# Row pitch of the SBUF activation buffers (normed input, mixer output, gated y, FFN hidden, attention output) widened by four elements

A Trainium2 kernel in raw Bass, reviewed for correctness before it was run.

## The reference

~~~python
import math
import jax, jax.numpy as jnp
from jax import lax
import numpy as np
D_MODEL = 1024
BATCH = 1
SEQ = 512
DEPTH = 2
N_MIXERS = 2
N_SSM_LAYERS = (DEPTH + 1) // 2
N_ATTN_LAYERS = DEPTH // 2
SSM_EXPAND = 2
D_INNER = SSM_EXPAND * D_MODEL
SSM_HEAD_DIM = 64
SSM_HEADS = D_INNER // SSM_HEAD_DIM
SSM_GROUPS = 8
SSM_STATE = 128
SSM_CONV = 4
SSM_CHUNK = 128
SSM_CONV_DIM = D_INNER + 2 * SSM_GROUPS * SSM_STATE
SSM_IN_DIM = 2 * D_INNER + 2 * SSM_GROUPS * SSM_STATE + SSM_HEADS
ATTN_HEAD_DIM = 64
ATTN_HEADS = D_MODEL // (2 * ATTN_HEAD_DIM)
ATTN_V_DIM = 2 * ATTN_HEAD_DIM
Q_BLOCK = 128
D_FF = 2816
FFN_CONV = 3
RMS_EPS = 1e-6
kernel_name = "hybrid_ssd_diffattn_convffn"
def rmsnorm(x, g):
    xf = x.astype(jnp.float32)
    y = xf * lax.rsqrt(jnp.mean(xf * xf, axis=-1, keepdims=True) + RMS_EPS)
    return (y * g.astype(jnp.float32)).astype(x.dtype)
def causal_dwconv(x, w, b):
    k_w = w.shape[0]
    s = x.shape[1]
    xp = jnp.pad(x, ((0, 0), (k_w - 1, 0), (0, 0)))
    y = xp[:, 0:s] * w[0]
    for k in range(1, k_w):
        y = y + xp[:, k:k + s] * w[k]
    return y + b
def ssd_chunked(xh, dA, Bm, Cm):
    b, s, h, p = xh.shape
    g, n = Bm.shape[2], Bm.shape[3]
    r = h // g
    l = SSM_CHUNK
    c = s // l
    x = xh.reshape(b, c, l, g, r, p)
    A = dA.reshape(b, c, l, g, r).transpose(0, 1, 3, 4, 2)
    Bc = Bm.reshape(b, c, l, g, n)
    Cc = Cm.reshape(b, c, l, g, n)
    A_cs = jnp.cumsum(A, axis=-1)
    causal = jnp.tril(jnp.ones((l, l), dtype=bool))
    seg = A_cs[..., :, None] - A_cs[..., None, :]
    L = jnp.exp(jnp.where(causal, seg, -jnp.inf))
    CB = jnp.einsum('bclgn,bcsgn->bcgls', Cc, Bc)
    y_diag = jnp.einsum('bcgls,bcgrls,bcsgrp->bclgrp', CB, L, x)
    decay = jnp.exp(A_cs[..., -1:] - A_cs)
    states = jnp.einsum('bcsgn,bcgrs,bcsgrp->bcgrpn', Bc, decay, x)
    chunk_decay = jnp.exp(A_cs[..., -1])
    def step(carry, inp):
        st, dec = inp
        return carry * dec[..., None, None] + st, carry
    init = jnp.zeros_like(states[:, 0])
    _, prev = lax.scan(step, init, (states.transpose(1, 0, 2, 3, 4, 5),
                                    chunk_decay.transpose(1, 0, 2, 3)))
    prev = prev.transpose(1, 0, 2, 3, 4, 5)
    y_off = jnp.einsum('bclgn,bcgrpn,bcgrl->bclgrp', Cc, prev, jnp.exp(A_cs))
    return (y_diag + y_off).reshape(b, s, h, p)
def mamba2_mixer(u, w_in, conv_w, conv_b, dt_bias, A_log, D_skip, norm_g, w_out):
    b, s, _ = u.shape
    f32 = jnp.float32
    proj = jnp.einsum('bsd,de->bse', u, w_in)
    z, xBC, dt = jnp.split(proj, [D_INNER, D_INNER + SSM_CONV_DIM], axis=-1)
    xBC = jax.nn.silu(causal_dwconv(xBC, conv_w, conv_b))
    xs, Bm, Cm = jnp.split(xBC, [D_INNER, D_INNER + SSM_GROUPS * SSM_STATE], axis=-1)
    xs = xs.reshape(b, s, SSM_HEADS, SSM_HEAD_DIM).astype(f32)
    Bm = Bm.reshape(b, s, SSM_GROUPS, SSM_STATE).astype(f32)
    Cm = Cm.reshape(b, s, SSM_GROUPS, SSM_STATE).astype(f32)
    dt = jax.nn.softplus(dt.astype(f32) + dt_bias.astype(f32))
    A = -jnp.exp(A_log.astype(f32))
    y = ssd_chunked(xs * dt[..., None], dt * A, Bm, Cm)
    y = y + xs * D_skip.astype(f32)[:, None]
    y = y.reshape(b, s, D_INNER) * jax.nn.silu(z.astype(f32))
    yg = y.reshape(b, s, SSM_GROUPS, D_INNER // SSM_GROUPS)
    yg = yg * lax.rsqrt(jnp.mean(yg * yg, axis=-1, keepdims=True) + RMS_EPS)
    y = yg.reshape(b, s, D_INNER) * norm_g.astype(f32)
    return jnp.einsum('bse,ed->bsd', y.astype(u.dtype), w_out)
def alibi_slopes(h):
    return jnp.exp2(-8.0 * jnp.arange(1, h + 1, dtype=jnp.float32) / h)
def diff_attention(u, w_qkv, lq1, lk1, lq2, lk2, subln_g, w_out, lambda_init):
    b, s, _ = u.shape
    f32 = jnp.float32
    H, dh = ATTN_HEADS, ATTN_HEAD_DIM
    qkv = jnp.einsum('bsd,de->bse', u, w_qkv)
    q, k, v = jnp.split(qkv, 3, axis=-1)
    q = q.reshape(b, s, H, 2, dh)
    k = k.reshape(b, s, H, 2, dh)
    v = v.reshape(b, s, H, ATTN_V_DIM)
    lam = (jnp.exp(jnp.sum(lq1.astype(f32) * lk1.astype(f32)))
           - jnp.exp(jnp.sum(lq2.astype(f32) * lk2.astype(f32))) + lambda_init)
    scale = dh ** -0.5
    slopes = alibi_slopes(H)
    kpos = jnp.arange(s)
    n_blk = s // Q_BLOCK
    def block(i):
        start = i * Q_BLOCK
        qb = lax.dynamic_slice_in_dim(q, start, Q_BLOCK, axis=1)
        sc = jnp.einsum('bqhtd,bkhtd->bhtqk', qb, k).astype(f32) * scale
        qpos = start + jnp.arange(Q_BLOCK)
        dist = (qpos[:, None] - kpos[None, :]).astype(f32)
        bias = -slopes[:, None, None, None] * dist
        sc = jnp.where(dist >= 0, sc + bias, -jnp.inf)
        pr = jax.nn.softmax(sc, axis=-1)
        a = pr[:, :, 0] - lam * pr[:, :, 1]
        return jnp.einsum('bhqk,bkhe->bqhe', a.astype(v.dtype), v)
    out = lax.map(block, jnp.arange(n_blk))
    out = out.transpose(1, 0, 2, 3, 4).reshape(b, s, H, ATTN_V_DIM)
    out = rmsnorm(out, subln_g) * (1.0 - lambda_init)
    return jnp.einsum('bse,ed->bsd', out.reshape(b, s, H * ATTN_V_DIM), w_out)
def conv_ffn(u, w_up, conv_w, conv_b, w_down):
    h = jnp.einsum('bsd,df->bsf', u, w_up)
    h = causal_dwconv(h, conv_w, conv_b)
    gate, up = jnp.split(h, 2, axis=-1)
    return jnp.einsum('bsf,fd->bsd', jax.nn.silu(gate) * up, w_down)
def setup_inputs(seed: int = 0) -> dict:
    key = jax.random.key(seed)
    ks = jax.random.split(key, 24)
    f32 = jnp.float32
    def nrm(k, shape, scale):
        return jax.random.normal(k, shape, f32) * scale
    NS, NA = N_SSM_LAYERS, N_ATTN_LAYERS
    dt0 = jnp.exp(jax.random.uniform(ks[4], (NS, SSM_HEADS), f32, math.log(1e-3), math.log(1e-1)))
    return {
        "x": nrm(ks[0], (BATCH, SEQ, D_MODEL), 1.0),
        "ssm_w_in": nrm(ks[1], (NS, D_MODEL, SSM_IN_DIM), D_MODEL ** -0.5),
        "ssm_conv_w": nrm(ks[2], (NS, SSM_CONV, SSM_CONV_DIM), SSM_CONV ** -0.5),
        "ssm_conv_b": nrm(ks[3], (NS, SSM_CONV_DIM), 0.02),
        "ssm_dt_bias": dt0 + jnp.log(-jnp.expm1(-dt0)),
        "ssm_A_log": jnp.log(jax.random.uniform(ks[5], (NS, SSM_HEADS), f32, 1.0, 16.0)),
        "ssm_D": 1.0 + nrm(ks[6], (NS, SSM_HEADS), 0.1),
        "ssm_norm_g": 1.0 + nrm(ks[7], (NS, D_INNER), 0.1),
        "ssm_w_out": nrm(ks[8], (NS, D_INNER, D_MODEL), D_INNER ** -0.5),
        "attn_w_qkv": nrm(ks[9], (NA, D_MODEL, 3 * D_MODEL), D_MODEL ** -0.5),
        "attn_lambda_q1": nrm(ks[10], (NA, ATTN_HEAD_DIM), 0.1),
        "attn_lambda_k1": nrm(ks[11], (NA, ATTN_HEAD_DIM), 0.1),
        "attn_lambda_q2": nrm(ks[12], (NA, ATTN_HEAD_DIM), 0.1),
        "attn_lambda_k2": nrm(ks[13], (NA, ATTN_HEAD_DIM), 0.1),
        "attn_subln_g": 1.0 + nrm(ks[14], (NA, ATTN_V_DIM), 0.1),
        "attn_w_out": nrm(ks[15], (NA, D_MODEL, D_MODEL), D_MODEL ** -0.5),
        "norm_mix_pre": 1.0 + nrm(ks[16], (DEPTH, D_MODEL), 0.1),
        "norm_mix_post": 1.0 + nrm(ks[17], (DEPTH, D_MODEL), 0.1),
        "norm_ffn_pre": 1.0 + nrm(ks[18], (DEPTH, D_MODEL), 0.1),
        "norm_ffn_post": 1.0 + nrm(ks[19], (DEPTH, D_MODEL), 0.1),
        "ffn_w_up": nrm(ks[20], (DEPTH, D_MODEL, 2 * D_FF), D_MODEL ** -0.5),
        "ffn_conv_w": nrm(ks[21], (DEPTH, FFN_CONV, 2 * D_FF), FFN_CONV ** -0.5),
        "ffn_conv_b": nrm(ks[22], (DEPTH, 2 * D_FF), 0.02),
        "ffn_w_down": nrm(ks[23], (DEPTH, D_FF, D_MODEL), D_FF ** -0.5),
    }
def reference(x, ssm_w_in, ssm_conv_w, ssm_conv_b, ssm_dt_bias, ssm_A_log, ssm_D, ssm_norm_g,
              ssm_w_out, attn_w_qkv, attn_lambda_q1, attn_lambda_k1, attn_lambda_q2,
              attn_lambda_k2, attn_subln_g, attn_w_out, norm_mix_pre, norm_mix_post,
              norm_ffn_pre, norm_ffn_post, ffn_w_up, ffn_conv_w, ffn_conv_b, ffn_w_down):
    for i in range(DEPTH):
        j = i // N_MIXERS
        hn = rmsnorm(x, norm_mix_pre[i])
        if i % N_MIXERS == 0:
            m = mamba2_mixer(hn, ssm_w_in[j], ssm_conv_w[j], ssm_conv_b[j], ssm_dt_bias[j],
                             ssm_A_log[j], ssm_D[j], ssm_norm_g[j], ssm_w_out[j])
        else:
            lambda_init = 0.8 - 0.6 * math.exp(-0.3 * i)
            m = diff_attention(hn, attn_w_qkv[j], attn_lambda_q1[j], attn_lambda_k1[j],
                               attn_lambda_q2[j], attn_lambda_k2[j], attn_subln_g[j],
                               attn_w_out[j], lambda_init)
        x = x + rmsnorm(m, norm_mix_post[i])
        hn = rmsnorm(x, norm_ffn_pre[i])
        f = conv_ffn(hn, ffn_w_up[i], ffn_conv_w[i], ffn_conv_b[i], ffn_w_down[i])
        x = x + rmsnorm(f, norm_ffn_post[i])
    return x
_drawn_inputs = setup_inputs
def setup_inputs(seed=0):
    import zlib
    import numpy as np
    out = dict(_drawn_inputs(seed))
    spreads = {}
    factors = {}
    for name, (base, spread) in spreads.items():
        noise = np.random.default_rng([zlib.crc32(name.encode()), seed]).standard_normal(out[name].shape)
        drawn = base * np.exp(spread * noise) if base else spread * noise
        out[name] = __import__('jax').numpy.asarray(drawn.astype(out[name].dtype))
    for name, factor in factors.items():
        out[name] = (out[name] * factor).astype(out[name].dtype)
    return out
~~~

## The kernel before

This version passed the check below.

Parts that the change does not touch are left out, as marked.

~~~python
import math
from contextlib import ExitStack, contextmanager
import numpy as np
import concourse.bass as bass
from concourse import mybir
F32 = mybir.dt.float32
F32R = mybir.dt.float32r
ALU = mybir.AluOpType
ACT = mybir.ActivationFunctionType
AX = mybir.AxisListType
P = 128
S = 512
NB = S // P
D = 1024
KC = D // P
DI = 2 * D
YC = DI // P
NG, HG, HD = 8, 4, 64
HS = NG * HG
SSM_T, FFN_T = 4, 3
NH, DH = 8, 64
DFF = 2816
FC = DFF // P
HU = FC // 2
UW = HU * P
EPS = 1e-6
LAMBDA_INIT = 0.8 - 0.6 * math.exp(-0.3 * 1)
MASKED = -1e30
NORM0 = 0
SSM0 = NORM0 + 8 * KC
SSMW = 4 * (SSM_T + 1) + 4
FFN0 = SSM0 + NG * SSMW
FFNW = 2 * (FFN_T + 1)
SUBLN = FFN0 + 2 * FC * FFNW
DTB = SUBLN + 1
ALOG = DTB + 1
NPAR = ALOG + 1
class Phase:
    def __init__(self, units, chunks, width, kind, prev):
        self.units, self.chunks, self.width, self.kind, self.prev = units, chunks, width, kind, prev
        self.U0 = prev.U0 + prev.units if prev else 0
        self.Q0 = prev.Q0 + prev.chunks if prev else 0
        self.before = {"in": 0, "out": 0}
        if prev:
            self.before = dict(prev.before)
            self.before[prev.kind] += prev.chunks
def phases():
    made, prev = [], None
    for units, chunks, width, kind in (
            (1 + 6 * NG, 1 + 6 * NG, KC * P, "in"), (2 * KC, KC, KC * P, "out"),
            (2 * FC, 2 * FC, KC * P, "in"), (2 * KC, KC, UW, "out"),
            (3 * NH, 3 * NH, KC * P, "in"), (KC, KC, KC * P, "out"),
            (2 * FC, 2 * FC, KC * P, "in"), (2 * KC, KC, UW, "out")):
        prev = Phase(units, chunks, width, kind, prev)
        made.append(prev)
    return made
class Chain:
    def __init__(self, sem):
        self.sem, self.n, self.dyn = sem, 0, 0
    def __call__(self, ins):
        ins.then_inc(self.sem, 1)
        self.n += 1
    def value(self):
        return self.n + self.dyn
    @contextmanager
    def loop(self, i, start, trips, per):
        first = self.n
        self.dyn = (i - start) * per
        yield
        assert self.n - first == per, (self.n - first, per)
        self.dyn = 0
        self.n = first + per * trips
def trunk(nc, x_in, w_mix, w_sout, w_up0, w_dn0, w_qkv, w_aout, w_up1, w_dn1, params, lam_in, out):
    ctx = ExitStack()
    with ctx:
        MIX, SOUT, UP0, DN0, QKV, AOUT, UP1, DN1 = PH = phases()
        dram_of = dict(zip(PH, (w_mix, w_sout, w_up0, w_dn0, w_qkv, w_aout, w_up1, w_dn1)))
        def sb(name, shape, dt=F32, scope=ctx):
            return scope.enter_context(nc.sbuf_tensor(name, shape, dt))
        def sem(name):
            return ctx.enter_context(nc.semaphore(name))
        x = sb("x", [P, KC, S])
        raw = sb("raw", [P, 2, UW])
        w_hi = sb("w_hi", [P, 2, UW], F32R)
        w_lo = sb("w_lo", [P, 2, UW], F32R)
        par = sb("par", [P, NPAR])
        lam_v = sb("lam_v", [P, 4 * DH])
        lam_p = sb("lam_p", [P, 2 * DH])
        lam_s = sb("lam_s", [P, 8])
        gsub = sb("gsub", [P, 1])
        slopes = sb("slopes", [P, NH])
        eps = sb("eps", [P, 1])
        ident = sb("ident", [P, P])
        ones = sb("ones", [P, P])
        mean_col = sb("mean_col", [P, 3])
        root = sb("root", [P, NB])
        spare = sb("spare", [P, 1])
        rcol = sb("rcol", [P, NB])
        rcol_hi, rcol_lo = sb("rcol_hi", [P, NB], F32R), sb("rcol_lo", [P, NB], F32R)
        diag_hi, diag_lo = sb("diag_hi", [P, NB, P], F32R), sb("diag_lo", [P, NB, P], F32R)
        ones_r = sb("ones_r", [P, P], F32R)
        r_pre = sb("r_pre", [P, S])
        ssq = sb("ssq", [P, S])
        sq = sb("sq", [P, 2, S])
        with ExitStack() as lap:
            first_raw = sb("first_raw", [P, 4, KC * P], scope=lap)
        hn_lo = sb("hn_lo", [P, KC, S], F32R)
        with ExitStack() as lap:
            mbuf = sb("mbuf", [P, KC, S], scope=lap)
        hn_hi = sb("hn_hi", [P, KC, S], F32R)
        with ExitStack() as lap:
            sq_all = sb("sq_all", [P, KC, S], scope=lap)
        with ExitStack() as ssm:
            with ExitStack() as lap:
                ybuf = sb("ybuf", [P, YC, S], scope=lap)
            y_lo = sb("y_lo", [P, YC, S], F32R, scope=ssm)
            with ExitStack() as lap:
                acs_bc = sb("acs_bc", [P, HG, S], scope=lap)
                sb("early_hi", [P, HG, S], scope=lap)
                xc = sb("xc", [P, 2, S], scope=lap)
                bT = sb("bT", [P, S], scope=lap)
                cT = sb("cT", [P, S], scope=lap)
                ug_s = sb("ug_s", [P, SSM_T - 1 + S], scope=lap)
                cv_s = sb("cv_s", [P, S], scope=lap)
                btok = sb("btok", [P, NB, P], scope=lap)
                xdd = sb("xdd", [P, NB, HG, HD], scope=lap)
            y_hi = sb("y_hi", [P, YC, S], F32R, scope=ssm)
            sb("gap", [P, 1024], scope=ssm)
            with ExitStack() as lap:
                d_v = sb("d_v", [HS, S], scope=lap)
                d_e = sb("d_e", [HS, S], scope=lap)
                d_z = sb("d_z", [HS, S], scope=lap)
                t_v, t_w, t_e, t_z, t_p = (sb(n, [P, NB * HS], scope=lap)
                                           for n in ("t_v", "t_w", "t_e", "t_z", "t_p"))
                d_acs = sb("d_acs", [HS, S], scope=lap)
                d_ea = sb("d_ea", [HS, 1], scope=lap)
                last_row = sb("last_row", [P, P], scope=lap)
            xdt = sb("xdt", [P, NB, HG, HD], scope=ssm)
            m_t = sb("m_t", [P, HG, S], scope=ssm)
            cs_t = sb("cs_t", [P, HG, S - P], scope=ssm)
            cbm = sb("cbm", [P, S], scope=ssm)
            prev = sb("prev", [P, NB - 1, HG, HD], scope=ssm)
            pdec = sb("pdec", [P, HG, HD], scope=ssm)
            yt = sb("yt", [P, 2, S], scope=ssm)
            zs = sb("zs", [P, 2, S], scope=ssm)
            tri = sb("tri", [P, P], scope=ssm)
            dt_tok = sb("dt_tok", [P, NB, HS], scope=ssm)
            nacs = sb("nacs", [P, NB, HS], scope=ssm)
            acs_tok = sb("acs_tok", [P, NB, HS], scope=ssm)
            wdec = sb("wdec", [P, NB, HS], scope=ssm)
            acs_g = sb("acs_g", [P, NB, HG], scope=ssm)
            ecs_bc = sb("ecs_bc", [P, HG, S], scope=ssm)
            own_raw = sb("own_raw", [P, KC * P], scope=ssm)
            own_hi, own_lo = sb("own_hi", [P, KC * P], F32R, scope=ssm), sb("own_lo", [P, KC * P], F32R, scope=ssm)
        with ExitStack() as ffn:
            h_hi = sb("h_hi", [P, FC, S], F32R, scope=ffn)
            h_lo = sb("h_lo", [P, FC, S], F32R, scope=ffn)
            with ExitStack() as lap:
                ug_f = sb("ug_f", [P, FFN_T - 1 + S], scope=lap)
                cg = sb("cg", [P, S], scope=lap)
                cu = sb("cu", [P, S], scope=lap)
                sg = sb("sg", [P, S], scope=lap)
                hb = sb("hb", [P, S], scope=lap)
            fy_hi, fy_lo = sb("fy_hi", [P, 2, KC * P], F32R, scope=ffn), sb("fy_lo", [P, 2, KC * P], F32R, scope=ffn)
            fx_hi, fx_lo = sb("fx_hi", [P, 2, KC * P], F32R, scope=ffn), sb("fx_lo", [P, 2, KC * P], F32R, scope=ffn)
        with ExitStack() as att:
            o_hi = sb("o_hi", [P, NH, S], F32R, scope=att)
            o_lo = sb("o_lo", [P, NH, S], F32R, scope=att)
            qT = sb("qT", [P, 2, S], scope=att)
            kT = sb("kT", [P, 2, S], scope=att)
            vT = sb("vT", [P, 2, S], scope=att)
            vtok = sb("vtok", [P, 2, NB, P], scope=att)
            dist_i = sb("dist_i", [P, S], mybir.dt.int32, scope=att)
            dist = sb("dist", [P, S], scope=att)
            sc = sb("sc", [P, 2, 2, S], scope=att)
            pr = sb("pr", [P, 2, 2, S], scope=att)
            at = sb("at", [P, NB, S], scope=att)
            aT = sb("aT", [P, NB, S], scope=att)
            ob = sb("ob", [P, S], scope=att)
            on = sb("on", [P, S], scope=att)
            with ExitStack() as lap:
                osq = sb("osq", [P, S], scope=lap)
                nmx = sb("nmx", [P, 2, 2], scope=lap)
                den = sb("den", [P, 2, 2], scope=lap)
                cf = sb("cf", [P, 2, 2], scope=lap)
            ay_hi, ay_lo = sb("ay_hi", [P, 2, KC * P], F32R, scope=att), sb("ay_lo", [P, 2, KC * P], F32R, scope=att)
            ax_hi, ax_lo = sb("ax_hi", [P, 2, KC * P], F32R, scope=att), sb("ax_lo", [P, 2, KC * P], F32R, scope=att)
        bank = [ctx.enter_context(nc.psum_tensor(f"bank{i}", [P, S], F32)) for i in range(2)]
        b_norm = ctx.enter_context(nc.psum_tensor("b_norm", [P, S], F32))
        b_x = ctx.enter_context(nc.psum_tensor("b_x", [P, 2, S], F32))
        b_cb = ctx.enter_context(nc.psum_tensor("b_cb", [P, S], F32))
        b_y = ctx.enter_context(nc.psum_tensor("b_y", [P, 2, S], F32))
        scores_in = (b_x, b_y)
        b_tr, b_pv = b_cb, b_norm
        scratch = nc.dram_tensor("scratch", [2, HS, S], F32).ap()
        par_in, lam_in_s, x_in_s = sem("par_in"), sem("lam_in_s"), [sem(f"x_in{m}") for m in range(KC)]
        raw_in, first_in = [sem("raw_in0"), sem("raw_in1")], [sem(f"first_in{j}") for j in range(4)]
        own_in = sem("own_in")
        acs_out, ecs_out, acs_in, ecs_in = sem("acs_out"), sem("ecs_out"), sem("acs_in"), sem("ecs_in")
        y_sent = sem("y_sent")
        hi_made, lo_made, unit_done = sem("hi_made"), sem("lo_made"), sem("unit_done")
        evac = {"in": sem("evac_in"), "out": sem("evac_out")}
        dve_done = sem("dve_done")
        consts = sem("consts")
        sq_ready, sq_added = sem("sq_ready"), sem("sq_added")
        part_done, part_squared, part_summed = sem("part_done"), sem("part_squared"), sem("part_summed")
        pre_squared, pre_added = sem("pre_squared"), sem("pre_added")
        part_added, part_added_pool = sem("part_added"), sem("part_added_pool")
        stat_ready, root_ready, diag_ready, bc_ready = (
            sem("stat_ready"), sem("root_ready"), sem("diag_ready"), sem("bc_ready"))
        rpre_copied = sem("rpre_copied")
        scaled, x_new = sem("scaled"), sem("x_new")
        hnhi_ready, hnlo_ready = sem("hnhi_ready"), sem("hnlo_ready")
# ... lines 214 to 240 left out
        N_CONST = 19
        MIX_CHAIN = 4 * (SSM_T - 1) + 10
        ATT_CHAIN = 2 * (4 * 3 + 4)
        order = ["pre0", "group"] + ["post1", "pre1", "post2", "pre2", "head"] + ["post3", "pre3", "post4"]
        norm_no, n = {}, 0
        for name in order:
            norm_no[name] = n
            n += {"group": NG, "head": NH}.get(name, 2 if name.startswith("post") else 1)
        squares0 = {"pre0": 0, **{f"post{b}": KC + (KC - 2) * (b - 1) for b in range(1, 5)}}
        added0 = {"pre0": 0, **{f"post{b}": KC - 1 + (KC - 2) * (b - 1) for b in range(1, 5)}}
# ... lines 251 to 255 left out
        WIDE = (UP0, QKV, UP1)
# ... lines 257 to 379 left out
        def in_unit(pe, ph, j, rep):
# ... lines 381 to 387 left out
            for c in range(KC):
                last = product(acc, slot_of(ph, rep), c, hn_hi[:, c, :], hn_lo[:, c, :],
                               c == 0, c == KC - 1)
            last.then_inc(unit_done, 1)
# ... lines 392 to 453 left out
        def first_unit(pe, j, mid=None):
# ... lines 455 to 457 left out
            for c in range(KC):
                last = product(mix_acc(j), slot_of(MIX, j), c, hn_hi[:, c, :], hn_lo[:, c, :], c == 0, c == KC - 1,
                               halves_of(MIX, j, True))
                if mid is not None and c == mid[0]:
                    mid[1]()
            last.then_inc(unit_done, 1)
        GAINS = {0: (None, (0, 0)), 1: ((0, 1), (0, 2)), 2: ((0, 3), (1, 0)), 3: ((1, 1), (1, 2)), 4: ((1, 3), None)}
        END = KC // 2 - 1
        PARTS_POOL = (0, 2, 4, 5, 6)
# ... lines 467 to 526 left out
        def boundary_pe(pe, b, nxt=None):
# ... lines 528 to 535 left out
            def chunk(j, c):
                pe.wait_ge(hnlo_ready, c + 1)
                return product(acc_of(nxt, j), slot_of(nxt, j), c, hn_hi[:, c, :], hn_lo[:, c, :],
                               c == 0, c == KC - 1)
            for j in range(2):
# ... lines 541 to 551 left out
        def wide_start(pe, b, nxt):
            def chunk(t, j, c):
                pe.wait_ge(hnlo_ready, hn_no(b, t, c))
                return product(first_acc(nxt, j)[:, tokens(t)], 0, c, hn_hi[:, c, tokens(t)], hn_lo[:, c, tokens(t)],
                               t == 0 and c == 0, t == 1 and c == KC - 1, halves_of(nxt, j, True))
            pe.wait_ge(lo_made, nxt.U0 + 4)
# ... lines 558 to 575 left out
        def boundary_act(act, b, nxt=None):
            if b == 0:
                for m in range(KC):
                    act.wait_ge(x_in_s[m], 16)
                    nc.scalar.activation(hn_hi[:, m, :], x[:, m, :], ACT.Copy,
                                         scale=gain(*GAINS[b][1], m)).then_inc(hnhi_ready, 1)
                    nc.scalar.activation(sq_all[:, m, :], x[:, m, :], ACT.Square).then_inc(sq_ready, 1)
# ... lines 583 to 592 left out
            def take(t, s):
# ... lines 594 to 598 left out
                nc.scalar.activation(sq[:, s, tokens(t)], part_acc(ph, t, s), ACT.Square).then_inc(part_squared, 1)
                ins = nc.scalar.activation(mbuf[:, 2 * END + s, tokens(t)], part_acc(ph, t, s), ACT.Copy)
                if t:
                    ins.then_inc(evac["out"], 1)
# ... lines 603 to 607 left out
            def chunk(t, m):
                act.wait_ge(x_new, x_no(b, t, m))
                nc.scalar.activation(hn_hi[:, m, tokens(t)], x[:, m, tokens(t)], ACT.Copy,
                                     scale=gain(*GAINS[b][1], m)).then_inc(hnhi_ready, 1)
                if m < 2:
# ... lines 613 to 637 left out
        def boundary_pool(pool, b, nxt=None):
# ... lines 639 to 647 left out
            for m in PARTS_POOL:
                pool.wait_ge(scaled, PARTS_POOL.index(m) + 1)
                nc.gpsimd.tensor_tensor(x[:, m, tokens(1)], x[:, m, tokens(1)], mbuf[:, m, tokens(1)],
                                        ALU.add).then_inc(part_added_pool, 1)
        def part_diag(dve, b, t):
# ... lines 653 to 659 left out
        def boundary_dve(dve, b, nxt=None):
            if b == 0:
                for m in range(KC):
                    dve.wait_ge(hnhi_ready, m + 1)
                    nc.vector.scalar_tensor_tensor(hn_lo[:, m, :], x[:, m, :], gain(*GAINS[b][1], m),
                                                   hn_hi[:, m, :].bitcast(F32), ALU.mult, ALU.subtract
                                                   ).then_inc(hnlo_ready, 1)
                    if m == 1:
# ... lines 668 to 679 left out
            def lo(t, m):
                dve.wait_ge(hnhi_ready, hn_no(b, t, m))
                nc.vector.scalar_tensor_tensor(hn_lo[:, m, tokens(t)], x[:, m, tokens(t)], gain(*GAINS[b][1], m),
                                               hn_hi[:, m, tokens(t)].bitcast(F32), ALU.mult, ALU.subtract
                                               ).then_inc(hnlo_ready, 1)
            def new_x(t, m):
                ch(nc.vector.scalar_tensor_tensor(mbuf[:, m, tokens(t)], mbuf[:, m, tokens(t)], gain(*GAINS[b][0], m),
                                                  part_norm(t)[:, tokens(t)], ALU.mult, ALU.mult))
                dve.wait_ge(dve_done, ch.value())
                nc.vector.tensor_tensor(x[:, m, tokens(t)], x[:, m, tokens(t)], mbuf[:, m, tokens(t)],
                                        ALU.add).then_inc(x_new, 1)
            def sum_square(t, m):
# ... lines 692 to 715 left out
        def end_dve(dve, b):
            for t in range(2):
# ... lines 718 to 721 left out
                def part_of(m):
                    return b_y[:, m // 4, tokens(m // 2 % 2)] if t and m not in PARTS_POOL else mbuf[:, m, tokens(t)]
                def scale(m):
                    ins = nc.vector.scalar_tensor_tensor(part_of(m), mbuf[:, m, tokens(t)], gain(*GAINS[b][0], m),
                                                         part_norm(t)[:, tokens(t)], ALU.mult, ALU.mult)
                    if t and m in PARTS_POOL:
# ... lines 728 to 758 left out
        def sout_start(pe):
            def part(u, ks):
                m = u % 4
                for k in ks:
                    pe.wait_ge(ylo_ready, Y_ORDER.index(k) + 1)
                    last = product(sout_acc(m), slot_of(SOUT, u), k % KC, y_hi[:, k, :], y_lo[:, k, :],
                                   k == Y_ORDER[0], k == YC - 1, halves_of(SOUT, u, True))
                return last
            def begin(u):
                pe.wait_ge(lo_made, SOUT.U0 + u + 1)
            first, rest, end = Y_ORDER[:KC], range(KC, YC - 2), range(YC - 2, YC)
            begin(0)
            wait_bank(pe, SOUT, 0)
# ... lines 772 to 794 left out
            for u in (6, 7):
                begin(u)
                part(u, range(KC, YC)).then_inc(unit_done, 1)
        def out_chunk_act(act, ph, m, rep, b, units_before):
            act.wait_ge(unit_done, ph.U0 + units_before)
# ... lines 800 to 805 left out
            square(act, f"post{b}", m, rep, acc[:]).then_inc(sq_ready, 1)
            nc.scalar.activation(mbuf[:, m, :], acc[:], ACT.Copy).then_inc(evac["out"], 1)
        def out_halves(eng, ph, i, split, chunk):
            if not (ph in (DN0, DN1) and isinstance(i, int) and i == 0):
# ... lines 810 to 964 left out
        def mix_pe(pe, g, begun=False):
# ... lines 966 to 977 left out
            norm_bcast(pe, norm_no["group"] + g - 1, split=True)
        def segments(act, g, first=False, heads=range(HG)):
            act.wait_ge(col_ready, g + 1)
            act.wait_ge(acs_in, 16 * g + 16)
            if not first:
                act.wait_ge(y_ready, g)
            for hh in heads:
                for c in range(NB):
                    ins = nc.scalar.activation(m_t[:, hh, c * P:(c + 1) * P], acs_bc[:, hh, c * P:(c + 1) * P],
                                               ACT.Relu, bias=acs_g[:, c, hh:hh + 1], scale=-1.0)
            if HG - 1 in heads:
                ins.then_inc(seg_ready, 1)
        def squares_act(act, g):
# ... lines 991 to 998 left out
        def mix_act(act, g, first=False, last=False):
# ... lines 1000 to 1030 left out
            if first:
                segments(act, g, True, range(HG // 2))
            else:
                ahead(split_hi, act, MIX, 6 + 6 * g, 6)
# ... lines 1035 to 1055 left out
            if first:
                split_hi(act, MIX, 9, 9)
                segments(act, g, True, range(HG // 2, HG))
            act.wait_ge(seg_ready, g + 1)
            nc.scalar.activation(m_t[:], m_t[:], ACT.Exp, scale=-1.0).then_inc(seg_exp, 1)
# ... lines 1061 to 1070 left out
        def scale_c(eng, g):
            eng.wait_ge(silu_ready, 6 * g + 4)
            eng.wait_ge(ecs_in, 16 * g + 16)
            if not (isinstance(g, int) and g == 0):
                eng.wait_ge(y_ready, g)
            eng.tensor_tensor(cs_t[:], cT[:, P:S].unsqueeze(1).to_broadcast([P, HG, S - P]),
                              ecs_bc[:, :, P:S], ALU.mult).then_inc(cs_ready, 1)
        def y_at(k):
            return ybuf[:, k, :]
        def mix_conv(dve, g, c, first):
            def mid():
# ... lines 1082 to 1138 left out
        def prev_dve(dve, g):
            dve.wait_ge(st_ready, g)
            dve.wait_ge(ecs_in, 16 * g)
            def st(c):
                return b_x[:, c // 2, (c % 2) * 2 * P:(c % 2) * 2 * P + 2 * P].rearrange("p (h d) -> p h d", h=HG)
            ch(nc.vector.tensor_copy(prev[:, 0, :, :], st(0)))
            for c in range(1, NB - 1):
                dve.wait_ge(dve_done, ch.value())
                ch(nc.vector.tensor_tensor(
                    pdec[:], prev[:, c - 1, :, :],
                    ecs_bc[:, :, (c + 1) * P - 1:(c + 1) * P].to_broadcast([P, HG, HD]), ALU.mult))
                dve.wait_ge(dve_done, ch.value())
                ins = nc.vector.tensor_tensor(prev[:, c, :, :], pdec[:], st(c), ALU.add)
# ... lines 1152 to 1154 left out
        def decay_dve(dve, g):
            dve.wait_ge(seg_exp, g)
            dve.wait_ge(cbm_ready, g)
            nc.vector.tensor_tensor(m_t[:], m_t[:], cbm[:].unsqueeze(1).to_broadcast([P, HG, S]),
                                    ALU.mult).then_inc(m_ready, 1)
        def mix_dve(dve, g, first=False, last=False):
            if not first:
                dve.wait_ge(seg_ready, g)
                nc.vector.tensor_copy(acs_g[:], acs_tok[:, :, bass.ds(HG * g, HG)]).then_inc(col_ready, 1)
            mix_conv(dve, g, 0, first)
            if first:
# ... lines 1166 to 1174 left out
            if first:
# ... lines 1176 to 1181 left out
                dve.wait_ge(tok_ready, 1)
                nc.vector.tensor_copy(acs_g[:], acs_tok[:, :, 0:HG]).then_inc(col_ready, 1)
                dve.wait_ge(dve_done, ch.value())
            mix_conv(dve, g, 2, first)
# ... lines 1186 to 1207 left out
            for wgt, dst in ((dt_tok, xdt), (wdec, xdd)):
# ... lines 1209 to 1212 left out
                for half in range(2):
                    ins = nc.vector.tensor_tensor(
                        dst[:, 2 * half:2 * half + 2, :, :],
                        b_x[:, half, :].rearrange("p (c h d) -> p c h d", c=2, h=HG),
                        wgt[:, 2 * half:2 * half + 2, bass.ds(HG * g, HG)].unsqueeze(3).to_broadcast([P, 2, HG, HD]),
                        ALU.mult)
            ins.then_inc(xw_ready, 1)
# ... lines 1220 to 1235 left out
        Y_ORDER = (4, 5, 6, 7, 0, 1, 2, 3) + tuple(range(YC // 2, YC))
        def y_split_act(act, ks):
            for k in ks:
                nc.scalar.activation(y_hi[:, k, :], y_at(k), ACT.Copy).then_inc(yhi_ready, 1)
        def y_split_dve(dve, ks):
            for k in ks:
                dve.wait_ge(yhi_ready, Y_ORDER.index(k) + 1)
                nc.vector.tensor_tensor(y_lo[:, k, :], y_at(k), y_hi[:, k, :].bitcast(F32),
                                        ALU.subtract).then_inc(ylo_ready, 1)
        def ffn_pe(pe, up, dn, layer):
# ... lines 1246 to 1248 left out
            in_unit(pe, up, 7, 7)
            with pe.Fori(2, FC // 2) as i:
                for r in range(4):
                    in_unit(pe, up, 4 * i + r, r)
            out_halves_pe(pe, dn, 0, h_hi, h_lo, HU, ready=lambda k: pe.wait_ge(hlo_ready, layer * FC + k + 1))
            with pe.Fori(1, END) as i:
                out_halves_pe(pe, dn, i, h_hi, h_lo, HU)
            pair_pe(pe, dn, 4 if dn is DN1 else 2, h_hi, h_lo, HU)
        def ffn_act(act, up, layer):
            def hidden_hi(m):
                act.wait_ge(hb_ready, layer * FC + m + 1)
                nc.scalar.activation(h_hi[:, m, :], hb[:], ACT.Copy).then_inc(hhi_ready, 1)
            def pair(m, rep, before=None, behind=None):
                if before is not None:
                    ahead(split_hi, act, up, before, rep)
                if not (isinstance(m, int) and m == 0):
                    hidden_hi(m - 1)
                act.wait_ge(conv_ready, 4 * NG + layer * 2 * FC + 2 * m + 1)
                if not (isinstance(m, int) and m == 0 and layer == 0):
                    act.wait_ge(hb_ready, layer * FC + m)
                nc.scalar.activation(sg[:], cg[:], ACT.Silu).then_inc(gate_ready, 1)
                if behind is not None:
                    ahead(split_hi, act, up, behind, rep + 1)
            pair(0, 5, 5, 6)
            pair(1, 6, None, 7)
            with act.Fori(1, FC // 2 - 1) as i:
                pair(2 * i, 0, 4 * i + 4, 4 * i + 5)
                pair(2 * i + 1, 2, 4 * i + 6, 4 * i + 7)
            pair(FC - 2, 44, 2 * FC, 2 * FC + 1)
            pair(FC - 1, 45, None, 46)
            hidden_hi(FC - 1)
        def ffn_pool(pool, dn):
            pool.wait_ge(lo_made, dn.U0 + 2)
        def ffn_dve(dve, up, layer):
            base = layer * FC
            def hidden_lo(m):
                dve.wait_ge(hhi_ready, base + m + 1)
                nc.vector.tensor_tensor(h_lo[:, m, :], hb[:], h_hi[:, m, :].bitcast(F32),
                                        ALU.subtract).then_inc(hlo_ready, 1)
            def pair(m, rep, gate=None, up_half=None, first=False):
# ... lines 1289 to 1311 left out
            pair(1, 2, None, 7, True)
            with dve.Fori(1, FC // 2 - 1) as i, ch.loop(i, 1, FC // 2 - 2, 4 * (FFN_T - 1)):
                pair(2 * i, 0, 4 * i + 4, 4 * i + 5)
                pair(2 * i + 1, 2, 4 * i + 6, 4 * i + 7)
            pair(FC - 2, 0, 2 * FC, 2 * FC + 1)
            pair(FC - 1, 2, None, 46)
            hidden_lo(FC - 1)
        def use(h, name):
            if isinstance(h, int) and h == 1:
                return {"v": 0, "t0": 1, "t1": 2}[name]
            return 5 * h + (3 - 10) + {"t2": 0, "t3": 1, "v": 2, "t0": 3, "t1": 4}[name]
        def aout_step(pe, j, c):
            if c == 0:
# ... lines 1325 to 1327 left out
                else:
                    pe.wait_ge(s_taken, 4 * NH - 1)
            pe.wait_ge(olo_ready, c + 1)
            last = product(aout_acc(j), 0, c, o_hi[:, c, :], o_lo[:, c, :], c == 0, c == KC - 1,
                           halves_of(AOUT, j, True))
            if c == KC - 1:
                last.then_inc(unit_done, 1)
        def att_pe(pe, h, b):
            proj = not (isinstance(h, int) and h >= NH)
            one = not (isinstance(h, int) and not 1 <= h <= NH)
            two = not (isinstance(h, int) and h < 2)
            rep = 3 * b
# ... lines 1340 to 1360 left out
            def fill(last_but_one=(), in_last=()):
                if not proj:
                    for j, c in in_last if late else last_but_one:
                        aout_step(pe, j, c)
            late = isinstance(h, int) and h == NH + 1
            started = isinstance(h, int) and h == 0
            starting = isinstance(h, int) and h == 1
# ... lines 1368 to 1414 left out
        def att_act(act, h, b):
            proj = not (isinstance(h, int) and h >= NH)
            one = not (isinstance(h, int) and not 1 <= h <= NH)
            two = not (isinstance(h, int) and h < 2)
            rep = 3 * b
# ... lines 1420 to 1438 left out
            if proj and not (isinstance(h, int) and h == 0):
                ahead(split_hi, act, QKV, 3 * h + 2, rep + 2)
            if isinstance(h, int) and h == NH:
                split_hi(act, AOUT, 2, 2)
            if two:
                copy_back(3, "t3", h - 2)
            if one:
                probs(0)
                probs(1)
            if isinstance(h, int) and h == NH:
                split_hi(act, AOUT, 3, 3)
            if proj and not (isinstance(h, int) and h == 0):
# ... lines 1451 to 1471 left out
            if two:
                act.wait_ge(on_ready, h - 1)
                nc.scalar.activation(o_hi[:, h - 2, :], on[:], ACT.Copy).then_inc(ohi_ready, 1)
        def att_dve(dve, h, b):
            proj = not (isinstance(h, int) and h >= NH)
            one = not (isinstance(h, int) and not 1 <= h <= NH)
            two = not (isinstance(h, int) and h < 2)
            rep = 3 * b
# ... lines 1480 to 1538 left out
            if proj:
                take(2, vT)
            if isinstance(h, int) and h == NH:
                split_lo_dve(dve, AOUT, 2)
            if two:
# ... lines 1544 to 1548 left out
            if two:
                dve.wait_ge(ohi_ready, h - 1)
                nc.vector.tensor_tensor(o_lo[:, h - 2, :], on[:], o_hi[:, h - 2, :].bitcast(F32),
                                        ALU.subtract).then_inc(olo_ready, 1)
                dve.wait_ge(olo_ready, h - 1)
            if isinstance(h, int) and h == NH - 1:
                dve.wait_ge(lo_made, AOUT.U0 + 1)
                split_lo_dve(dve, AOUT, 1)
            if isinstance(h, int) and h == NH:
                split_lo_dve(dve, AOUT, 3)
        def att_rounds(eng, part, chained=None, plain=2, end=0):
            for h in range(plain):
                part(eng, h, h % 2)
            with eng.Fori(plain // 2, NH // 2 - end // 2) as i:
                if chained is None:
                    part(eng, 2 * i, 0)
                    part(eng, 2 * i + 1, 1)
                else:
                    with ch.loop(i, 1, NH // 2 - 1 - end // 2, chained):
                        part(eng, 2 * i, 0)
                        part(eng, 2 * i + 1, 1)
            for h in range(NH - end, NH):
                part(eng, h, h % 2)
            part(eng, NH, 0)
            part(eng, NH + 1, 1)
        block = ctx.enter_context(nc.Block())
        @block.sync
        def _(sp):
# ... lines 1577 to 1590 left out
            sp.wait_ge(acs_out, 16)
            sp.dma_start(acs_bc[:], scratch[0, 0:HG, :].partition_broadcast(P)).then_inc(acs_in, 16)
            load_unit(sp, MIX, 8, 8)
            sp.wait_ge(ecs_out, 16)
            sp.dma_start(ecs_bc[:], scratch[1, 0:HG, :].partition_broadcast(P)).then_inc(ecs_in, 16)
            load_unit(sp, MIX, 9, 9)
            def group(g):
                for c in range(6):
                    if c == 5:
                        sp.wait_ge(prev_ready, g)
                        sp.wait_ge(cs_ready, g)
                        rows = scratch[1, bass.ds(HG * g, HG), :]
                        sp.dma_start(ecs_bc[:], rows.partition_broadcast(P)).then_inc(ecs_in, 16)
                    if not (isinstance(g, int) and c < 3):
                        load_unit(sp, MIX, 1 + 6 * g + c, 1 + c)
                    if c == 1:
                        sp.wait_ge(seg_ready, g)
                        rows = scratch[0, bass.ds(HG * g, HG), :]
                        sp.dma_start(acs_bc[:], rows.partition_broadcast(P)).then_inc(acs_in, 16)
            group(1)
            with sp.Fori(2, NG) as g:
# ... lines 1612 to 1629 left out
        def _(pool):
# ... lines 1631 to 1643 left out
            for i, width in enumerate((D, DI // NG, 2 * DH)):
                const(nc.gpsimd.memset(mean_col[:, i:i + 1], 1.0 / width))
            for h in range(NH):
                const(nc.gpsimd.memset(slopes[:, h:h + 1], 2.0 ** (-8.0 * (h + 1) / NH)))
            const(nc.gpsimd.memset(tri[:], 0.0))
            picked(tri[:], 0, -1, ALU.is_gt, 1.0)
# ... lines 1650 to 1665 left out
            def att_pool(eng, h, b):
                for j in range(3):
                    if not (isinstance(h, int) and (h >= NH or h == 0 or h == NH - 1 and j == 2)):
                        ahead(split_lo, eng, QKV, 3 * h + 2 + j, 3 * b + 2 + j)
                    if isinstance(h, int) and h == 0 and j == 1:
# ... lines 1671 to 1676 left out
        def _(act):
# ... lines 1678 to 1686 left out
            act.wait_ge(skip_ready, 2 * NG)
            y_split_act(act, range(YC // 2, YC - 4))
            split_hi(act, SOUT, 2, 2)
            act.wait_ge(st_ready, NG)
            act.wait_ge(y_normed, YC - 2)
            y_split_act(act, range(YC - 4, YC - 2))
            split_hi(act, SOUT, 3, 3)
            split_hi(act, SOUT, 4, 4)
# ... lines 1695 to 1697 left out
            split_hi(act, SOUT, 6, 6)
            for k in range(YC - 2, YC):
                act.wait_ge(y_normed, k + 1)
                y_split_act(act, [k])
# ... lines 1702 to 1709 left out
        def _(dve):
# ... lines 1711 to 1727 left out
            decay_dve(dve, NG)
            y_split_dve(dve, range(YC // 2, YC - 6))
            split_lo_dve(dve, SOUT, 3)
            y_split_dve(dve, range(YC - 6, YC - 2))
            split_lo_dve(dve, SOUT, 4)
            y_gate_dve(dve, NG)
# ... lines 1734 to 1736 left out
            y_norm_dve(dve, NG)
            y_split_dve(dve, range(YC - 2, YC))
            out_phase_dve(dve, SOUT, 1, UP0, first=7)
            ffn_dve(dve, UP0, 0)
# ... lines 1741 to 1752 left out
        def _(pe):
# ... lines 1754 to 1759 left out
            sout_start(pe)
            out_halves_pe(pe, SOUT, 2, y_hi, y_lo, KC)
            pair_pe(pe, SOUT, 1, y_hi, y_lo, KC)
            boundary_pe(pe, 1, UP0)
            ffn_pe(pe, UP0, DN0, 0)
# ... lines 1765 to 1768 left out
            for j in (4, 5):
                pe.wait_ge(lo_made, AOUT.U0 + j + 1)
                pe.wait_ge(evac["out"], AOUT.before["out"] + j - 3)
                for c in range(KC):
                    last = product(acc_of(AOUT, j), slot_of(AOUT, j), c, o_hi[:, c, :], o_lo[:, c, :],
                                   c == 0, c == KC - 1)
                last.then_inc(unit_done, 1)
# ... lines 1776 to 1822 left out
def kernel(**inputs):
# ... lines 1824 to 1851 left out
    args = [nc.dram_tensor(k, v.shape, F32, kind="ExternalInput").ap() for k, v in arrays.items()]
    out = nc.dram_tensor("out", (P, KC, S), F32, kind="ExternalOutput").ap()
# ... lines 1854 to 1857 left out
~~~

## The change

The change gives the activation buffers named in the title a pitch of S + 4 fp32 elements, one 16-byte SBUF line more than the 2 KiB power of two. A helper `rows` allocates the padded tensor and hands back the view `[:, :, 0:S]`, so the code that indexes `[:, k, :]` stays as it is. `early_hi` grows by 32 elements so that the rows of `y_hi` written early still have room of their own beside `acs_bc`, and row 8 still starts on `xc`.

~~~diff
--- before.py
+++ after.py
@@ -22,8 +22,9 @@
 DFF = 2816
 FC = DFF // P
 HU = FC // 2
 UW = HU * P
+LINE = 4
 EPS = 1e-6
 LAMBDA_INIT = 0.8 - 0.6 * math.exp(-0.3 * 1)
 MASKED = -1e30
 NORM0 = 0
@@ -78,8 +79,10 @@
         def sb(name, shape, dt=F32, scope=ctx):
             return scope.enter_context(nc.sbuf_tensor(name, shape, dt))
         def sem(name):
             return ctx.enter_context(nc.semaphore(name))
+        def rows(name, n, dt=F32, scope=ctx):
+            return sb(name, [P, n, S + LINE], dt, scope)[:, :, 0:S]
         x = sb("x", [P, KC, S])
         raw = sb("raw", [P, 2, UW])
         w_hi = sb("w_hi", [P, 2, UW], F32R)
         w_lo = sb("w_lo", [P, 2, UW], F32R)
@@ -103,29 +106,29 @@
         ssq = sb("ssq", [P, S])
         sq = sb("sq", [P, 2, S])
         with ExitStack() as lap:
             first_raw = sb("first_raw", [P, 4, KC * P], scope=lap)
-        hn_lo = sb("hn_lo", [P, KC, S], F32R)
+        hn_lo = rows("hn_lo", KC, F32R)
         with ExitStack() as lap:
-            mbuf = sb("mbuf", [P, KC, S], scope=lap)
-        hn_hi = sb("hn_hi", [P, KC, S], F32R)
+            mbuf = rows("mbuf", KC, scope=lap)
+        hn_hi = rows("hn_hi", KC, F32R)
         with ExitStack() as lap:
             sq_all = sb("sq_all", [P, KC, S], scope=lap)
         with ExitStack() as ssm:
             with ExitStack() as lap:
-                ybuf = sb("ybuf", [P, YC, S], scope=lap)
-            y_lo = sb("y_lo", [P, YC, S], F32R, scope=ssm)
+                ybuf = rows("ybuf", YC, scope=lap)
+            y_lo = rows("y_lo", YC, F32R, ssm)
             with ExitStack() as lap:
                 acs_bc = sb("acs_bc", [P, HG, S], scope=lap)
-                sb("early_hi", [P, HG, S], scope=lap)
+                sb("early_hi", [P, HG * S + 2 * HG * LINE], scope=lap)
                 xc = sb("xc", [P, 2, S], scope=lap)
                 bT = sb("bT", [P, S], scope=lap)
                 cT = sb("cT", [P, S], scope=lap)
                 ug_s = sb("ug_s", [P, SSM_T - 1 + S], scope=lap)
                 cv_s = sb("cv_s", [P, S], scope=lap)
                 btok = sb("btok", [P, NB, P], scope=lap)
                 xdd = sb("xdd", [P, NB, HG, HD], scope=lap)
-            y_hi = sb("y_hi", [P, YC, S], F32R, scope=ssm)
+            y_hi = rows("y_hi", YC, F32R, ssm)
             sb("gap", [P, 1024], scope=ssm)
             with ExitStack() as lap:
                 d_v = sb("d_v", [HS, S], scope=lap)
                 d_e = sb("d_e", [HS, S], scope=lap)
@@ -152,10 +155,10 @@
             ecs_bc = sb("ecs_bc", [P, HG, S], scope=ssm)
             own_raw = sb("own_raw", [P, KC * P], scope=ssm)
             own_hi, own_lo = sb("own_hi", [P, KC * P], F32R, scope=ssm), sb("own_lo", [P, KC * P], F32R, scope=ssm)
         with ExitStack() as ffn:
-            h_hi = sb("h_hi", [P, FC, S], F32R, scope=ffn)
-            h_lo = sb("h_lo", [P, FC, S], F32R, scope=ffn)
+            h_hi = rows("h_hi", FC, F32R, ffn)
+            h_lo = rows("h_lo", FC, F32R, ffn)
             with ExitStack() as lap:
                 ug_f = sb("ug_f", [P, FFN_T - 1 + S], scope=lap)
                 cg = sb("cg", [P, S], scope=lap)
                 cu = sb("cu", [P, S], scope=lap)
@@ -163,10 +166,10 @@
                 hb = sb("hb", [P, S], scope=lap)
             fy_hi, fy_lo = sb("fy_hi", [P, 2, KC * P], F32R, scope=ffn), sb("fy_lo", [P, 2, KC * P], F32R, scope=ffn)
             fx_hi, fx_lo = sb("fx_hi", [P, 2, KC * P], F32R, scope=ffn), sb("fx_lo", [P, 2, KC * P], F32R, scope=ffn)
         with ExitStack() as att:
-            o_hi = sb("o_hi", [P, NH, S], F32R, scope=att)
-            o_lo = sb("o_lo", [P, NH, S], F32R, scope=att)
+            o_hi = rows("o_hi", NH, F32R, att)
+            o_lo = rows("o_lo", NH, F32R, att)
             qT = sb("qT", [P, 2, S], scope=att)
             kT = sb("kT", [P, 2, S], scope=att)
             vT = sb("vT", [P, 2, S], scope=att)
             vtok = sb("vtok", [P, 2, NB, P], scope=att)
~~~

## The check

The check is the build for the chip, then a run in the instruction-level simulator with its race detector on. The run must end, and the outputs must be finite and agree with the reference within bounds. The ways it can end:

A. it passes
B. a data race: two accesses to the same memory (SBUF, PSUM or DRAM) that nothing orders, a PSUM bank conflict among them
C. a semaphore race: a wait that different increments can meet, or an increment or clear that is not ordered with a wait and can change what the wait sees
D. deadlock or hang: instructions wait on each other for ever, whether the build finds the cycle, the simulator stops, or the run times out
E. NaN or inf turns up in an output or on the way
F. wrong values: finite, but they differ from the reference by more than the check allows
G. a read of memory that was never written or still holds another tile's data, or an access out of bounds
H. the build refuses the kernel: no space, an operand or instruction that the hardware rules do not allow, or a check of the builder such as low-precision accumulation
I. the chip stops the program with an error

## The review, before the run

Arithmetic, instruction order and semaphores are unchanged. The risk is that scoped buffers share addresses, so a new pitch changes which buffers overlap. Offsets below are in fp32 elements, with 32-byte alignment assumed: from the start of `y_hi` in the first section, from the start of `hn_lo` in the one on `first_raw`, and from the start of the `ffn`/`att` scopes for the FFN and attention buffers.

**`y_hi` over the mixer's lap buffers.**
- Rows 4..7 take [2064, 4124) of `y_hi`. `acs_bc` is [0, 2048), `early_hi` is [2048, 4128) and `xc` starts at 4128, so the early rows touch only the placeholder. Rows 0..3 reach 2060, into `acs_bc` and unused `early_hi`.
- Rows 8..11 take [4128, 6188), over `xc`, `bT`, `cT` and now the first 12 elements of `ug_s` (start 6176). One wait, `act.wait_ge(skip_ready, 2 * NG)`, precedes all four rows, so crossing between `xc`, `bT` and `cT` adds no new condition.
- The last conv reads of `ug_s` precede `conv_ready`. ACT must meet that to make `cT`, ahead of this write in its own queue.
- Row 13 ends at 7220 and now touches `btok` (about 7208). Rows 12 and 13 follow `act.wait_ge(st_ready, NG)`, after the states matmul, the natural last reader of `btok`. Rows 14 and 15 come later still.
- `xdd` ends near 8744. `y_hi` plus `gap` reach 9280, so `xdt` and what follows stay clear.

**Pairs with equal pitch.** `mbuf`/`hn_hi` and `ybuf`/`y_lo` are padded alike, so row m still lies exactly on row m and the in-place order holds.

**`first_raw` under `hn_lo`.** Slots are 1024 wide and rows are now 516 apart. Row 1 spills 4 elements into slot 1, row 3 spills 12 into slot 2, row 5 spills 20 into slot 3. The spill lies in the second token half. The first-half writes, [516m, 516m+256), stay inside slot m//2, so even a wait per slot would hold if the first half goes first. PE waits `nxt.U0 + 4` for all four units. The matching DVE wait is not shown.

**`sq_all` under `ybuf`.** Row 1 of `ybuf` touches row 2 of `sq_all`. The sum of squares that gives `r_pre` precedes any y.

**`fy`/`fx` over the SSM buffers.** The `ffn` scope moves by 176 and the SSM tail by 128, a drift of 48. `fy_hi` slot 0 gains `yt[0:48]`, slot 1 gains `zs[0:48]`, and `fy_lo` slot 0 gains `tri[0:48]`. The UP0 splits belong to the SOUT output phase, `out_phase_dve(dve, SOUT, 1, UP0, first=7)`. That follows the last `y_normed` waits, so gate and mask are finished. The `fx` pairs are the same as before.

**`ay`/`ax` against the FFN.** `ay_hi` starts at 22592, while `h_lo` now ends at 22704. Only `h_lo` row 21 meets `ay_hi` slot 0, and it is written after every UP1 unit. `ug_f`, `cg`, `cu`, `sg` and `hb` fall on the same `ay` slots as before.

**Attention over `h_lo`.** `dist_i` and `dist` stay within rows 1..3, in the same half of DN0's contraction. `on` ends at 22592, below `fy_hi`.

**Capacity.** The deepest point, the end of the SSM scope, is about 56,840 elements or 227,360 bytes, against 226,592 before. The SBUF page of the Trainium skill gives 224 KiB active, 229,376 bytes, so about 2 KB remain. The former version already exceeded the 208 KiB left after the usual descriptor scratch, so that carve-out must be reduced in lines not shown. How far is unknown.

**Views and types.** All visible uses are `[:, k, :]` or `[:, k, tokens(t)]`, some with `.bitcast(F32)`. None flattens rows. Dynamic indexing of an AP already occurs on `scratch`. Row starts are 16-byte aligned and pad columns are never read. The local `rows` in `group` shadows the helper harmlessly.

Least trusted: the SSM tail, for both its remaining space and the 48-element drift under `fy`.

A 0.79, B 0.08, C 0.01, D 0.01, E 0.01, F 0.02, G 0.02, H 0.05, I 0.01

Forecast: A

## The result

The version read memory that it had not written, or went out of bounds.

~~~text
RuntimeError: Attempt to read data for sbuf tensor h_lo (id: 79) accessed memory that's potentially conflicting with
  - ay_hi (line 80, 
~~~

## The repair

A later version passed the same check. Against the failing version:

~~~diff
--- before.py
+++ after.py
@@ -175,18 +175,19 @@
             vtok = sb("vtok", [P, 2, NB, P], scope=att)
             dist_i = sb("dist_i", [P, S], mybir.dt.int32, scope=att)
             dist = sb("dist", [P, S], scope=att)
             sc = sb("sc", [P, 2, 2, S], scope=att)
             pr = sb("pr", [P, 2, 2, S], scope=att)
             at = sb("at", [P, NB, S], scope=att)
             aT = sb("aT", [P, NB, S], scope=att)
             ob = sb("ob", [P, S], scope=att)
             on = sb("on", [P, S], scope=att)
+            sb("past_h", [P, 2 * (FC - NH) * LINE], scope=att)
             with ExitStack() as lap:
                 osq = sb("osq", [P, S], scope=lap)
                 nmx = sb("nmx", [P, 2, 2], scope=lap)
                 den = sb("den", [P, 2, 2], scope=lap)
                 cf = sb("cf", [P, 2, 2], scope=lap)
             ay_hi, ay_lo = sb("ay_hi", [P, 2, KC * P], F32R, scope=att), sb("ay_lo", [P, 2, KC * P], F32R, scope=att)
             ax_hi, ax_lo = sb("ax_hi", [P, 2, KC * P], F32R, scope=att), sb("ax_lo", [P, 2, KC * P], F32R, scope=att)
         bank = [ctx.enter_context(nc.psum_tensor(f"bank{i}", [P, S], F32)) for i in range(2)]
         b_norm = ctx.enter_context(nc.psum_tensor("b_norm", [P, S], F32))
~~~

## Why

**The fault.** The change widens the rows in two scopes that share addresses, and the scopes grow by different amounts. `h_hi = rows("h_hi", FC, F32R, ffn)` and `h_lo` pad 44 rows, which adds 44 × 4 = 176 elements. `o_hi = rows("o_hi", NH, F32R, att)` and `o_lo` pad 16 rows, which adds 64. Nothing else below `ay_hi` in the `att` scope grew.

Offsets below are in fp32 elements per partition, from the common start of the `ffn` and `att` scopes.

- Before the change, `h_lo` ended at 2 × 22 × 512 = 22528. In `att`, `o_hi` and `o_lo` took 8192, and `qT` through `on` took 14336, so `ay_hi` also began at 22528. The end of `h_lo` and the start of `ay_hi` met exactly.
- After the change, `h_lo` ends at 2 × 22 × 516 = 22704. `ay_hi` begins at 8256 + 14336 = 22592, because `osq`, `nmx`, `den` and `cf` belong to a closed `lap`.
- The overlap is 112 elements. Row 21 of `h_lo` holds data in [22188, 22700), so its columns 404 to 511 lie in slot 0 of `ay_hi`. The last four overlapped elements are padding. Row 20 ends at 22184 and is clear.

**How the message comes about.** The code splits weights for the next wide phase ahead of time. `WIDE = (UP0, QKV, UP1)` names those phases, and `wide_start` opens with `pe.wait_ge(lo_made, nxt.U0 + 4)`, so four units are ready before it starts. While DN0 still contracts over `h_hi` and `h_lo`, units of the phase after it, QKV, can already be made. If they go into `ay_hi`, weights land on row 21 of `h_lo` before its last read. That read then meets bytes that belong to `ay_hi`, which is what the tool reports.

The assignment of QKV to `ay_hi` and the moment of the split stand in lines left out, so they are inferred by elimination. For UP0 and UP1 units, row 21 of the same layer is written later, by `hidden_lo(FC - 1)`, and DN0 or DN1 would read its own bytes. Anything split for AOUT comes after DN0 has finished. DN1 has no wide phase behind it.

**The repair.** Its one new line is `sb("past_h", [P, 2 * (FC - NH) * LINE], scope=att)`. It reserves 2 × 14 × 4 = 112 elements, exactly the difference in padding. `ay_hi` then starts at 22592 + 112 = 22704, where `h_lo` ends and where `fy_hi` starts.

The line stands before the `lap`, so `osq`, `nmx`, `den` and `cf` move with `ay_hi` and keep their old overlay on it. The placeholder is entered in `att` itself, so it still counts when `ay_hi` is placed.

This cures the fault: the two tensors no longer share a byte, whatever the order of their accesses. The rest of the hunk is context.

**Not settled.** The message is cut off. The exact read, the unit written over it and the trip are not shown.

## On a chip

Harm on a chip is likely. Part of DN0's low-half operand, tokens 404 to 511 of row 21, would hold weights in place of activations, and nothing in the code shown would detect it. This rests on the address arithmetic; no chip run is shown.

## The review in hindsight

The review found the overlap and then closed it wrongly: "Only `h_lo` row 21 meets `ay_hi` slot 0, and it is written after every UP1 unit." That argument covers UP1 alone among the phases whose weights might pass through `ay_hi`. The allocation of phases to `ay_hi` is in lines left out, so the review could not look it up, but it also had no line to rest this on.

Visible code argued for caution. `WIDE = (UP0, QKV, UP1)` puts QKV beside UP1, and `wide_start` waits for four ready units. A QKV unit split during DN0 is exactly the case in which `h_lo` is still being read.

The old sizes gave a second sign. `h_lo` ended at 22528 and `ay_hi` began at 22528, so two scopes had met without a byte to spare. The change had enlarged `early_hi` to keep another such meeting point, and nothing similar was done in `att`. The review printed both new numbers, 22592 and 22704, yet gave G only 0.02 and named the SSM tail as the least trusted place.

## What to carry to other kernels

When scopes share addresses and a change alters the row pitch, compute the old and the new end of every tensor against the start of each tensor that was its neighbour in the other scope. An exact meeting in the old layout is a condition to preserve wherever the two tensors can be live together, and scopes with different row counts drift apart: here by 2 × (22 − 8) × 4 = 112 elements. If an overlap is new and the lines that say who uses the buffer cannot be seen, treat it as live in every phase that prefetches, and check the last reader of the old data as well as its writer.
